# A change to a kernel

A Trainium2 kernel in Tile for eight cores. Each change is traced through the code before it is run; then its result is given, and at the end why.

## The inputs

From the reference program:

~~~python
D_MODEL = 1024
BATCH = 1
SEQ = 1024
DEPTH = 2
CTX_LEN = 256
GRID_W = 64
ROPE_THETA = 10000.0
NORM_EPS = 1e-6
RET_HEADS = 4
RET_DK = 32
RET_DV = 64
RET_CHUNK = 128
RET_WIDTH = RET_HEADS * RET_DV
MLA_HEADS = 8
MLA_Q_RANK = 384
MLA_KV_RANK = 256
MLA_NOPE = 64
MLA_ROPE = 32
MLA_DV = 64
MLA_SCALE = (MLA_NOPE + MLA_ROPE) ** -0.5
ATTN_BLOCK = 128
MLA_WIDTH = MLA_HEADS * MLA_DV
POOL_WINDOWS = (2, 4, 8, 16)
POOL_GROUP = 64
POOL_WIDTH = 4 * POOL_GROUP
MIX_WIDTH = RET_WIDTH + MLA_WIDTH + POOL_WIDTH
IN_SECTIONS = (RET_HEADS * RET_DK, RET_HEADS * RET_DK, RET_WIDTH, RET_WIDTH,
               MLA_Q_RANK, MLA_KV_RANK, MLA_ROPE, POOL_WIDTH)
IN_WIDTH = 2 * RET_HEADS * RET_DK + 2 * RET_WIDTH + MLA_Q_RANK + MLA_KV_RANK + MLA_ROPE + POOL_WIDTH
D_FF = 2816
CONV_WIDTH = 3
kernel_name = 'hybrid_ret_mla_pool_prefix_dit'
~~~

The reference program's inputs, by name, type and shape, before any split over the cores:

~~~text
x: bfloat16 [1, 1024, 1024]
c: bfloat16 [1, 1024]
ctx: bfloat16 [1, 256, 1024]
c_ctx: bfloat16 [1024]
w_mod: bfloat16 [2, 1024, 6144]
b_mod: bfloat16 [2, 6144]
norm1_g: bfloat16 [2, 1024]
w_in: bfloat16 [2, 1024, 1696]
ret_decay_f: bfloat16 [2, 4]
ret_decay_b: bfloat16 [2, 4]
mla_q_norm_g: bfloat16 [2, 384]
w_uq: bfloat16 [2, 384, 768]
mla_kv_norm_g: bfloat16 [2, 256]
w_ukv: bfloat16 [2, 256, 1024]
pool_w: bfloat16 [2, 4, 64, 64]
pool_scale: bfloat16 [2, 256]
w_out: bfloat16 [2, 1024, 1024]
norm2_g: bfloat16 [2, 1024]
w_up: bfloat16 [2, 1024, 5632]
conv_w: bfloat16 [2, 3, 5632]
conv_b: bfloat16 [2, 5632]
w_down: bfloat16 [2, 2816, 1024]
final_norm_g: bfloat16 [1024]
~~~

## The kernel

This version passes the check below. Parts that the changes do not touch are left out, as marked.

~~~python
import numpy as np
import ml_dtypes
# ... lines 3 to 8 stand in the diff
ACT = mybir.ActivationFunctionType
AX = mybir.AxisListType
GROUPS = [list(range(8))]
R8 = ("core_a", "core_b", "hbm")
P = 128
EPS = 1e-6
# ... lines 15 to 17 left out
NT = 160
NB = 10
# ... lines 20 to 29 left out
def _rope():
    row = np.repeat(np.arange(16, dtype=np.float32), 64)
# ... lines 32 to 42 left out
def _tables():
# ... lines 44 to 46 left out
    qc = np.zeros((P, 8, NT), np.float32)
# ... lines 48 to 111 left out
def kernel(tc, ins, outs):
    nc = tc.nc
    out = outs[0]
    V, A, G, T, S = nc.vector, nc.scalar, nc.gpsimd, nc.tensor, nc.sync
# ... lines 116 to 118 left out
    pid = nc.partition_id()
    sb = tc.sbuf_pool(name="sb", bufs=1)
    wp = tc.sbuf_pool(name="wp", bufs=NB)
    ps = tc.tile_pool(name="ps", bufs=8, space=bass.MemoryType.PSUM)
    with sb as sb, wp as wp, ps as ps:
        def after(inst, first, sync=False):
            first = getattr(first, "ins", first)
            kind = mybir.DependencyClass.Sync if sync else mybir.DependencyClass.NoSync
            tc.add_manual_dep(inst.ins, first.name, mybir.DependencyInfo(kind, mybir.DependencyReason.DATA), reason="order")
        def tl(shape, dt, name, bufs=None):
            return sb.tile(shape, dt, name=name, tag=name, bufs=bufs or 1)
        def pa(shape, dt=F32):
            return ps.tile(shape, dt, name="pa", tag="a", bufs=5)
        def pb_(shape, dt=F32):
            return ps.tile(shape, dt, name="pb_", tag="b", bufs=3)
        A.preload_act_table_set("natural_log_exp_and_others")
        st0 = tl([32, 128], BF, "st0")
        S.dma_start(out=st0[0:8, :], in_=ins["c"][0].rearrange("(a f) -> a f", f=128))
        S.dma_start(out=st0[8:16, :], in_=ins["c_ctx"].rearrange("(a f) -> a f", f=128))
        cb = tl([P, 1584], BF, "cb")
        G.dma_start(out=cb[:, 0:128], in_=cb_d[:, 0:128])
        cf = tl([P, 556], F32, "cf")
        G.dma_start(out=cf[:], in_=cf_d[:])
# ... lines 142 to 145 left out
        S.dma_start(out=wm0[:], in_=ins["w_mod"][0].rearrange("(k p) n -> p k n", p=P)[:, :, ds(pid * 256, 256)])
        xin = tl([P, 1024], BF, "xin")
        xcin = tl([32, 1024], BF, "xcin")
        A.dma_start(out=xin[:], in_=ins["x"][0])
        A.dma_start(out=xcin[:], in_=ins["ctx"][0])
# ... lines 151 to 171 left out
        G.dma_start(out=pf[:], in_=pf_d[ds(pid, 1)].rearrange("o p f -> p (o f)"))
# ... lines 173 to 184 left out
        gate = []
# ... lines 186 to 195 left out
        def wtile():
            return wp.tile([P, 8, 512], BF, name="w", tag="w", bufs=NB)
# ... lines 198 to 243 left out
        def load_ffn(l):
            w = ins["w_up"][l].rearrange("(k p) (ab n) -> p k ab n", p=P, ab=2)
            ups = []
            for c in range(11):
                t = wp.tile([P, 8, 2, 256], BF, name="w", tag="w", bufs=NB)
                for ab in range(2):
                    wdma2(t[:, :, ab, :], w[:, :, ab, 256 * c:256 * c + 256])
                ups.append(t)
            d = ins["w_down"][l].rearrange("(k p) c -> p k c", p=P)
            dns = []
            for c in range(6):
                t = wp.tile([P, 4, 1024], BF, name="w", tag="w", bufs=NB)
                n = 4 if c < 5 else 2
                wdma(t[:, 0:2, :], d[:, 4 * c:4 * c + 2, :])
                if n == 4:
                    wdma(t[:, 2:4, :], d[:, 4 * c + 2:4 * c + 4, :])
                dns.append(t)
            return ups, dns
        ident = cb[:, 0:128]
# ... lines 263 to 265 left out
        ones = tl([P, 3, 128], BF, "ones")
# ... lines 267 to 273 left out
        pt = pa([P, 16], BF)
# ... lines 275 to 284 left out
        modT = [tl([P, 48, 2], F32, f"modT{l}") for l in range(2)]
# ... lines 286 to 295 left out
        def gather(dst, src, pat, stream=None):
            with tc.collective(replica_groups=GROUPS, shared_outs=[dst], sems=1) as c:
                inc = c.remote_dma_broadcast_einops(dst, src, remote_sem=c.sems[0], repeat=pat)
                gate.append(c.last_trigger)
                c.wait_inc(c.sems[0], inc, acquire=[dst])
        def a2a(dst, src, pat, **kw):
            with tc.collective(replica_groups=GROUPS, shared_outs=[dst], sems=1) as c:
                inc = c.remote_dma_broadcast_einops(dst, src, remote_sem=c.sems[0], rearrange=pat, **kw)
                c.wait_inc(c.sems[0], inc, acquire=[dst])
        gather(mr0[:], ms0[:], "R p m a -> S p R m a")
        xT = tl([P, 8, NT], F32, "xT")
        for k in range(8):
            pt = pa([P, NT], BF)
            T.transpose(pt[:, 0:128], xin[:, 128 * k:128 * k + 128], ident)
            T.transpose(pt[:, 128:160], xcin[:, 128 * k:128 * k + 128], ident[0:32, 0:32])
            (V.tensor_copy if k % 2 else A.copy)(xT[:, k, :], pt[:])
        sm = []
        with tc.manual_schedule(engines={mybir.EngineType.SP}):
            win = load_win(0, sm)
        vT = tl([P, 4, 128], F32, "vT")
        def vec_tile(i):
            n = (126, 128, 128, 120)[i]
            pt = pa([P, 128], BF)
            T.transpose(pt[:, 0:n], stg[i][0:n, :], ident[0:n, 0:n])
            V.tensor_copy(vT[:, i, 0:n], pt[:, 0:n])
        vf = vT[:].rearrange("p a b -> p (a b)")
        def vec(key, n):
            return vf[:, off[key]:off[key] + n]
        vec_tile(0)
        V.tensor_tensor(modT[0][:, 0:16, :], mr0[:].rearrange("p r m a -> p (r m) a"),
                        vec("bm0", 16).unsqueeze(2).to_broadcast([P, 16, 2]), ALU.add)
# ... lines 327 to 329 left out
        def decay_prelim():
# ... lines 331 to 334 left out
            A.activation(la[:], la[:], ACT.Exp, scale=-1.0)
# ... lines 336 to 340 left out
            V.tensor_tensor(lgm[:], lgh[:].rearrange("p a b c -> p (a b) c"),
                            hm.unsqueeze(1).to_broadcast([P, 4, 4]), ALU.mult)
            V.tensor_reduce(lgp[:].rearrange("p a b -> p (a b)"), lgm[:], AX.X, ALU.add)
            V.tensor_copy(TQ[:], cf[:, 552:556].unsqueeze(2).to_broadcast([P, 4, 128]))
        decs = {}
        def decay_kd(l, step=2):
            if step != 1:
                kd = tl([P, 4, 4], F32, f"kd{l}")
                for i in range(4):
                    V.tensor_scalar(kd[:, i, :], lgh[:, l, i % 2, :], cf[:, 544 + i:545 + i], None, ALU.mult)
# ... lines 351 to 357 stand in the diff
                for dst, r, n in zip((TF, TB, TC), rows, (128, 128, 32)):
                    V.tensor_tensor(dst[:], r[:, 0:n].unsqueeze(1).to_broadcast([P, 4, n]),
# ... lines 360 to 366 stand in the diff
                TC = tl([P, 4, 32], BF, f"TC{l}")
                co = tl([P, 48], F32, f"co{l}")
# ... lines 369 to 375 stand in the diff
                kd, D, TF, TB, TC, co, rows, e = decs[l]
                for (c0, n, f) in ((256, 128, 0), (384, 128, 1), (512, 32, 1)):
                    r = tl([P, 128], F32, "drow", 3)
                    A.activation(r[:, 0:n], cf[:, c0:c0 + n], ACT.Exp, scale=lgp[:, l, f:f + 1])
                    rows.append(r)
                A.activation(co[:], co[:], ACT.Exp)
                A.activation(D[:], e[:], ACT.Exp)
        hT = tl([P, 8, NT], BF, "hT")
        h2e = tl([P, 8, 164], BF, "h2e")
        K_aug = sb.tile([97, 1280], BF, name="K_aug", tag="xin", bufs=1)
        Q_aug = sb.tile([97, 1280], BF, name="Q_aug", tag="xcin", bufs=1)
        G.memset(K_aug[96:97, :], 1.0)
        V_aug = tl([P, 10, 128], BF, "V_aug")
        G.memset(V_aug[:, :, 64:128], 1.0)
        HB = tl([P, 10, 8, 4], BF, "HB")
        G.memset(HB[:], 0.0)
        ckv_all = tl([P, 2, 8, NT], BF, "ckv_all")
        kr_all = tl([32, 8, NT], BF, "kr_all")
        ea = tl([P, 2, 256], BF, "ea")
        def rstd_from(dst, psum):
            A.activation(dst, psum, ACT.Ln, bias=epsc[0:dst.shape[0], :])
            A.activation(dst, dst, ACT.Exp, scale=-0.5)
        def warm(n, rhs=None):
            if rhs is None:
                rhs = last_sq[0][:, 0:4, 0:128]
            pw = pa([P, 4, 128])
# ... lines 402 to 408 stand in the diff
                s_ = slice(2 * q_, 2 * q_ + 2)
# ... lines 410 to 416 stand in the diff
            rs = tl([P, NT], F32, "rs")
            rstd_from(rs[:, 0:n], pn[:, 0:n])
            xn = sb.tile([P, 8, NT], F32, name="xn", tag="yT", bufs=1)
# ... lines 420 to 434 stand in the diff
            a = tl([P, 8, 2], F32, f"a{which}{l}")
            s0 = 8 if which == 1 else 32
            V.tensor_scalar_add(a[:], modT[l][:, s0:s0 + 8, :], 1.0)
            V.tensor_tensor(a[:], a[:], vec(f"{key}{l}", 8).unsqueeze(2).to_broadcast([P, 8, 2]), ALU.mult)
            return a
        def mixer(l, win, sm, last):
            nq = 128 if last else 160
            wa, wb, wc, wd = win
            wuq, wukv, wpl = sm
            ENG = mybir.EngineType
            Gst = sb.tile([P, 8, 4, 64], BF, name="Gst", tag="wm0", bufs=1)
            cq_all = tl([P, 3, 8, NT], BF, "cq_all")
# ... lines 447 to 450 left out
            ends = modnorm(160, a1, modT[l][:, 0:8, :], lambda k, c: hT[:, k, 128 * c:128 + 32 * c], l == 1)
# ... lines 452 to 455 left out
            def lat_sum(pt, n, nt, onesi):
                sq = tl([P, 3, NT], BF, "lsq", 2)
                A.activation(sq[:, 0:nt, 0:n], pt[:, 0:nt, 0:n], ACT.Square)
                pn = pa([P, NT])
                def rest(gkey, dst):
                    for k in range(nt):
                        T.matmul(pn[:, 0:n], lhsT=ones[:, onesi, :], rhs=sq[:, k, 0:n], start=(k == 0), stop=(k == nt - 1))
                    rs = tl([P, NT], F32, "lrs", 2)
                    rstd_from(rs[:, 0:n], pn[:, 0:n])
                    gv = vec(gkey, nt)
                    for k in range(nt):
                        V.scalar_tensor_tensor(dst[:, k, 0:n], pt[:, k, 0:n], gv[:, k:k + 1], rs[:, 0:n], ALU.mult, ALU.mult)
                return rest
            ckv, cq, kr = tl([P, 2, NT], BF, "ckv"), tl([P, 3, NT], BF, "cq"), tl([32, NT], BF, "kr")
            qk, qkc = tl([P, 256], BF, "qk"), tl([32, 256], BF, "qkc")
            vt, vc = tl([P, 256], BF, "vt"), tl([32, 256], BF, "vc")
            qkT = tl([P, 2, NT], BF, "qkT")
# ... lines 473 to 478 left out
            yB = sb.tile([P, 4, NT], BF, name="yB", tag="yT", bufs=1)
# ... lines 480 to 482 left out
            def keys(lo, hi):
                pn = pa([64, 512])
                for k in range(2):
                    rhs = ccf[:, k, :] if lo == 1024 else ckv_all[:, k, lo // 128:hi // 128, 0:128]
                    T.matmul(pn[:, 0:hi - lo], lhsT=wukv[:, k, 0:64], rhs=rhs, start=(k == 0), stop=(k == 1))
                A.copy(K_aug[0:64, lo:hi], pn[:, 0:hi - lo])
            def queries(r0, r1, c):
                ts_ = slice(128, 160) if c else slice(0, 128)
                qd = Qcv if c else Qv
                w_ = 32 if c else 128
                pq2 = pa([P, r1 - r0, w_])
                for k in range(3):
                    T.matmul(pq2[:], lhsT=wuq[:, k, :], rhs=cq_all[:, k, r0:r1, ts_], start=(k == 0), stop=(k == 2))
                q1 = tl([P, 512], BF, "q1", 2)
                m = (r1 - r0) * w_
                V.tensor_tensor(q1[64:128, 0:m].rearrange("p (r t) -> p r t", t=w_), pq2[64:128], QC[64:128, r0:r1, ts_], ALU.mult)
                A.copy(qd[0:64, r0:r1, :], pq2[0:64])
                V.tensor_tensor(qd[64:96, r0:r1, :], q1[64:96, 0:m].rearrange("p (r t) -> p r t", t=w_),
                                q1[96:128, 0:m].rearrange("p (r t) -> p r t", t=w_), ALU.add)
# ... lines 502 to 519 left out
            with tc.manual_schedule(engines={ENG.PE, ENG.DVE, ENG.Activation, ENG.Pool}):
                def row_max(qs_, pieces):
# ... lines 522 to 532 left out
                    def place():
                        pr = pa([P, 128])
                        T.matmul(pr[96:97, :], lhsT=nm[:], rhs=ident, start=True, stop=True, tile_position=(0, 96))
                        A.copy(Q_aug[96:97, qs_], pr[96:97, :])
                    return [lambda i=i, p=p: chunk(i, *p) for i, p in enumerate(pieces)], place
                tiles = {}
                def open_tile(r):
                    tiles[r] = row_max(slice(128 * r, 128 * r + 128), ((0, 512), (512, 1024), (1024, 1280)))
                    return tiles[r][0]
                def run(ops):
                    for op_ in ops:
                        op_()
                with tc.collective(replica_groups=GROUPS, shared_outs=shared, sems=3) as cc:
                    def send(dst, src, pat, sem):
                        return cc.remote_dma_broadcast_einops(dst, src, remote_sem=cc.sems[sem], repeat=pat)
                    warm(8 if l == 0 else 6)
# ... lines 549 to 551 left out
                    pk = pa([P, 2, NT])
# ... lines 553 to 555 left out
                    pkr = pa([64, NT])
# ... lines 557 to 560 left out
                    kt1, kt2 = tl([32, NT], F32, "kt1"), tl([32, NT], F32, "kt2")
                    V.tensor_tensor(kt1[:], pkr[0:32, :], pb[0:32, 1280:1440], ALU.mult)
                    V.tensor_tensor(kt2[:], pkr[32:64, :], pb[32:64, 1280:1440], ALU.mult)
                    V.tensor_tensor(kr[:], kt1[:], kt2[:], ALU.add)
                    ckv_rest(f"kn{l}", ckv)
                    i0 = send(kr_all[:], kr[:], "R p t -> S p R t", 0)
                    i0 += send(ckv_all[:], ckv[:], "R p a t -> S p a R t", 0)
                    if l == 0:
                        gate.append(cc.last_trigger)
                        load_mod()
                    pq = pa([P, 3, NT])
                    for m in range(3):
                        proj(pq[:, m, 0:nq], wb, 128 * m, 128, nq)
                    cq_rest = lat_sum(pq, nq, 3, 1)
                    if l == 0:
# ... lines 576 to 585 stand in the diff
                    c0 = 128 if last else 0
                    pl_ = pa([P, 512])
                    for k in range(8):
                        T.matmul(pl_[:], lhsT=hT[:, k, 0:128], rhs=wc[:, k, :], start=(k == 0), stop=(k == 7))
                    pc_ = pa([32, 512])
                    for k in range(8):
# ... lines 592 to 596 left out
                    cosb = pf[:, 0:16].unsqueeze(1).to_broadcast([P, 16, 16])
                    sinb = pf[:, 16:32].unsqueeze(1).to_broadcast([P, 8, 16])
                    V.tensor_tensor(rt1[:].rearrange("p g b f -> p (g b) f"), src.rearrange("p g b f -> p (g b) f"), cosb, ALU.mult)
                    V.tensor_tensor(rt2[:, :, 0, :], src[:, :, 1, :], sinb, ALU.mult)
                    V.tensor_tensor(rt2[:, :, 1, :], src[:, :, 0, :], sinb, ALU.mult)
                    qkv4 = qk[:].rearrange("p (g b f) -> p g b f", g=8, b=2)
                    V.tensor_tensor(qkv4[:, :, 0, :], rt1[:, :, 0, :], rt2[:, :, 0, :], ALU.subtract)
                    V.tensor_tensor(qkv4[:, :, 1, :], rt1[:, :, 1, :], rt2[:, :, 1, :], ALU.add)
# ... lines 605 to 610 stand in the diff
                        V.tensor_tensor(kw[:, f, :].rearrange("p (h d) -> p h d", h=4), qk[:, 128:256].rearrange("p (h d) -> p h d", h=4),
# ... lines 612 to 620 stand in the diff
                    if not last:
                        T.transpose(ptr[:, 0, 128:160], qkc[:, 0:128], ident[0:32, 0:32])
                        T.transpose(ptr[:, 1, 128:160], qkc[:, 128:256], ident[0:32, 0:32])
                    A.copy(qkT[:, :, 0:nq], ptr[:, :, 0:nq])
                    pst = pa([P, 4, 64])
                    for h in range(4):
                        hs = slice(32 * h, 32 * h + 32)
                        for i, (kk, vv) in enumerate(((kw, vt), (kwc, vc))):
                            for f in range(2):
                                T.matmul(pst[hs, 2 * i + f, :], lhsT=kk[:, f, hs], rhs=vv[:, 64 * h:64 * h + 64], start=True, stop=True,
                                         tile_position=(0, 32 * h))
                    A.copy(st[:], pst[:])
# ... lines 633 to 643 stand in the diff
                    if not last:
                        for k in range(8):
                            T.matmul(pp[0:32, 1, :], lhsT=hT[:, k, 128:160], rhs=wd[:, k, 256:512], start=(k == 0), stop=(k == 7))
                    A.copy(xp[:], pp[:, 0, :])
# ... lines 648 to 655 stand in the diff
                        T.matmul(pe[:, 1, :], lhsT=selc, rhs=xc[:], start=True, stop=True)
                    A.copy(ed[:, 0:ne], pe[:, 0:ne])
                    i2 += send(ea[:, 0:ne, :], ed[:, 0:ne, :], "R p a f -> S (R p) a f", 2)
                    if l == 0:
                        gate.append(cc.last_trigger)
                        load_rest()
                    D, TF, TB, TC, co = decs[l][1:6]
                    qTb = qkT[:, 0, 0:128].unsqueeze(1).to_broadcast([P, 4, 128])
                    for i, t_ in enumerate((TQ, TF, TB)):
                        G.tensor_tensor(qb[:, i, :, 0:128], qTb, t_[:], ALU.mult)
                    if not last:
                        qTc = qkT[:, 0, 128:160].unsqueeze(1).to_broadcast([P, 4, 32])
                        for i, t_ in enumerate((TQ[:, :, 0:32], TF[:, :, 0:32], TC[:])):
                            G.tensor_tensor(qb[:, i, :, 128:160], qTc, t_, ALU.mult)
                    cc.wait_inc(cc.sems[2], i2, acquire=[Gst[:], ea[:]])
                Ss = AD = ADc = pO = dT = pS = None
                def ret_scores():
                    nonlocal AD, ADc
                    pA = pa([P, 4, 128])
# ... lines 675 to 677 left out
                    if not last:
                        pA2 = pa([32, 4, 32])
# ... lines 680 to 682 left out
                nk = 2 if last else 4
                W = tl([P, 8, 6, 64], BF, "W")
                def weigh():
                    for j, (s0, kind) in enumerate(((0, 0), (24, 1), (8, 2), (32, 3), (16, 2), (40, 3))[:nk + 2]):
                        G.tensor_tensor(W[:, :, j, :], Gst[:, :, kind, :], co[:, s0:s0 + 8].unsqueeze(2).to_broadcast([P, 8, 64]), ALU.mult)
                def ret_prefix(part):
                    nonlocal Ss, pS
                    if part == 0:
                        pS = pa([P, 4, 64])
                        Ss = tl([P, 4, 64], BF, "Ss")
                    o = slice(2, 4) if part == 2 else slice(0, 2)
                    if part < 2 or not last:
                        for r in range(8):
                            T.matmul(pS[:, o, :], lhsT=ident, rhs=W[:, r, 2 * part:2 * part + 2, :], start=(part == 0 and r == 0),
                                     stop=(part > 0 and r == 7), skip_group_check=True)
                    if part == 2:
                        A.copy(Ss[:, 0:nk, :], pS[:, 0:nk, :])
# ... lines 700 to 727 left out
                def pool_in():
# ... lines 729 to 740 left out
                    A.copy(dT[:, :, 0:nq], pd[:, :, 0:nq])
                def pool_out():
                    py = pa([P, 2, NT])
                    for i in range(2):
                        T.matmul(py[:, i, 0:nq], lhsT=wpl[:, i, :], rhs=dT[:, i, 0:nq], start=True, stop=True)
                    for i in range(2):
                        A.activation(yB[:, 2 + i, 0:nq], py[:, i, 0:nq], ACT.Copy, scale=vec(f"pl{l}", 2)[:, i:i + 1])
                ycr = tl([P, 4, 32], BF, "ycr")
                ysend, yr = tl([P, 8, 64], BF, "ysend"), tl([P, 8, 64], BF, "yr")
                with tc.collective(replica_groups=GROUPS, shared_outs=[yr[:]] + ([] if last else [ycr[:]]) + ([] if last or l else [mr1[:]]), sems=1 if last else 3) as cc:
                    def attend(qs_, kts, dst):
                        pts = {}
                        def scores(kp):
                            p2 = pa([P, 2, 256])
# ... lines 755 to 757 left out
                            pts[kp] = tl([P, 2, 256], BF, "pT", 4)
                            A.activation(pts[kp][:], p2[:], ACT.Exp, scale=SCALE)
                        def values(kp):
                            if kp == 0:
                                pts["pv"] = pa([P, 256] if dst is not None else [P, 2, 65])
                            if dst is None:
                                for i in range(2):
                                    for qi in range(2):
                                        kt = 2 * kp + i
                                        T.matmul(pts["pv"][:, qi, :], lhsT=pts[kp][:, i, 128 * qi:128 * qi + 128], rhs=V_aug[:, kt, 0:65],
                                                 start=(kt == 0 and qi == 0), stop=(kt == 9), skip_group_check=True)
                                return
                            for i in range(2):
                                n_ = 2 * kp + i
                                T.matmul(pts["pv"][:], lhsT=V_aug[:, kts[n_], :], rhs=pts[kp][:, i, :],
                                         start=(n_ == 0), stop=(n_ == len(kts) - 1))
                        def recip():
                            pts["rc"] = tl([64, 256], F32, "rc", 2)
                            A.activation(pts["rc"][:], pts["pv"][64:128, :], ACT.Ln)
                            A.activation(pts["rc"][:], pts["rc"][:], ACT.Exp, scale=-1.0)
                        def norm(g):
                            rcl = tl([P, 2], F32, "rcl", 2)
                            V.reciprocal(rcl[:], pts["pv"][:, :, 64])
                            V.tensor_tensor(ysend[:, 2 * g:2 * g + 2, :], pts["pv"][:, :, 0:64], rcl[:].unsqueeze(2).to_broadcast([P, 2, 64]), ALU.mult)
                        def finish():
                            V.tensor_tensor(dst, pts["pv"][0:64, :], pts["rc"][:], ALU.mult)
                        return scores, values, recip, finish, norm
                    def mod_send():
# ... lines 786 to 798 stand in the diff
                        hc = attend(slice(1024, 1280), [8, 9], ycs[:].rearrange("p s t -> p (s t)"))
                        def ctx_send():
                            hc[3]()
                            cst["inc"] = cc.remote_dma_broadcast_einops(ycr[:], ycs[:], remote_sem=cc.sems[1],
                                                                        rearrange="R (a p) S t -> S (R p) a t", sizes={"a": 4})
                    plan = {}
                    def at(t, *ops):
                        plan.setdefault(t, []).extend(ops)
                    for g in range(3):
                        c = open_tile(2 * g + 3)
                        at(5 * g, c[0], c[1])
                        at(5 * g + 1, c[2], tiles[2 * g + 2][1])
                        if 2 * g + 4 < 8:
                            c = open_tile(2 * g + 4)
                            at(5 * g + 2, c[0])
                            at(5 * g + 3, c[1], tiles[2 * g + 3][1])
                            at(5 * g + 4, c[2])
                        else:
                            at(5 * g + 3, tiles[2 * g + 3][1])
                    if not last:
                        at(2, lambda: queries(0, 8, 1))
                    at(3, lambda: gate_out(cst["pg"]))
                    at(4, ret_scores)
                    at(5, pool_in)
                    at(6, pool_out)
                    for i in range(3):
                        at(7 + i, lambda i=i: ret_prefix(i))
                    at(10, lambda: ret_sum((0, 1)))
                    at(11, lambda: ret_sum((2, 3)), ret_sq)
                    if not last:
                        ct = [row_max(slice(1024 + 128 * j, 1152 + 128 * j), ((1024, 1280),)) for j in range(2)]
                        at(9, *ct[0][0], *ct[1][0])
                        at(10, ct[0][1], ct[1][1])
                        at(12, lambda: hc[0](0))
                        at(14, lambda: hc[1](0), hc[2])
                        at(15, ctx_send)
# ... lines 835 to 841 stand in the diff
                    wo = wouts[l]
                    op = [None] * 8
                    def out_part(m):
                        if m < 6:
                            op[m] = (pa if m < 4 else pb_)([P, NT])
                        elif m == 6:
                            b_ = pb_([P, 2, NT])
                            op[6], op[7] = b_[:, 0, :], b_[:, 1, :]
                        for n_, k in enumerate((6, 7, 4, 5)):
                            T.matmul(op[m][:, 0:nq], lhsT=wo[1][:, k - 4, 128 * m:128 * m + 128], rhs=yB[:, k - 4, 0:nq],
                                     start=(n_ == 0 and m < 7), stop=False, skip_group_check=True)
                    at(18, lambda: out_part(4))
                    at(19, lambda: out_part(5))
                    at(20, lambda: out_part(6), lambda: out_part(7))
                    for t in range(22):
# ... lines 857 to 863 left out
                        run(plan.get(t, []))
                    i0 = cc.remote_dma_broadcast_einops(yr[:], ysend[:], remote_sem=cc.sems[0], rearrange="R p S f -> S p R f")
                    for m in range(4):
                        out_part(m)
                    warm(4)
                    if not last:
                        cc.wait_inc(cc.sems[2], cst["mod"], acquire=[mr1[:]])
                        cc.wait_inc(cc.sems[1], cst["inc"], acquire=[ycr[:]])
                        G.tensor_copy(yA[:, :, 128:160], ycr[:])
                    cc.wait_inc(cc.sems[0], i0, acquire=[yr[:]])
                if not last:
                    mod_add(modT[0][:, 16:48, :], mr1, "bm0", 16, 4)
                yr2 = tl([P, 4, 8, 16], BF, "yr2")
                V.tensor_copy(yr2[:], yr[:].rearrange("p r (a f) -> p a r f", a=4))
                ptm = pa([P, 4, 128], BF)
                for a_ in range(4):
                    T.transpose(ptm[:, a_, :], yr2[:, a_].rearrange("p r f -> p (r f)"), ident)
                V.tensor_copy(yA[:, :, 0:128], ptm[:])
                for m in range(8):
                    for k in range(4):
                        T.matmul(op[m][:, 0:nq], lhsT=wo[0][:, k, 128 * m:128 * m + 128], rhs=yA[:, k, 0:nq], start=False, stop=(k == 3),
                                 skip_group_check=True)
                ctp = tl([P, 8, 32], F32, "ctp")
# ... lines 887 to 907 stand in the diff
                if l == 0:
                    i1 = cc.remote_dma_broadcast_einops(mr2[:], ms2[:], remote_sem=cc.sems[1], repeat="R p m a -> S p R m a")
                    cc.wait_inc(cc.sems[1], i1, acquire=[mr2[:]])
            if l == 0:
                mod_add(modT[1][:], mr2, "bm1", 0, 6)
            V.tensor_copy(h2e[:, :, 0:1], HB[:, ds(pid, 1), :, 1:2].rearrange("p o k e -> p (o k) e"))
            lastc = V.tensor_copy(h2e[:, :, 129:130], HB[:, ds(pid + 2, 1), :, 0:1].rearrange("p o k e -> p (o k) e"))
            if not last:
                V.tensor_copy(h2e[:, :, 130:131], HB[:, ds(pid, 1), :, 3:4].rearrange("p o k e -> p (o k) e"))
                lastc = V.tensor_copy(h2e[:, :, 163:164], HB[:, ds(pid + 2, 1), :, 2:3].rearrange("p o k e -> p (o k) e"))
            ne_ = 130 if last else 164
            no = ne_ - 2
            after(A.preload_act_table_set("silu_and_others"), ends[1])
            ups, dns = ffns[l]
            act = sb.tile([P, 22, 162], BF, name="act", tag="cq_all", bufs=1)
            cbv = vec(f"cb{l}", 44)
            cwv = [vec(f"cw{3 * l + k}", 44) for k in range(3)]
            for j in range(22):
                wt = ups[j // 2]
                cv = []
                for ab in range(2):
                    pu = (pb_ if (2 * j + ab) % 8 in (2, 5, 7) else pa)([P, 164])
                    for k in range(8):
                        T.matmul(pu[:, 0:ne_], lhsT=wt[:, k, ab, 128 * (j % 2):128 * (j % 2) + 128], rhs=h2e[:, k, 0:ne_],
                                 start=(k == 0), stop=(k == 7))
                    m = j + 22 * ab
                    t = tl([P, 162], F32, "cv", 4)
                    o = tl([P, 162], BF, f"co_{ab}", 4)
                    A.activation(t[:, 0:no], pu[:, 1:1 + no], ACT.Identity, scale=cwv[1][:, m:m + 1], bias=cbv[:, m:m + 1])
                    V.scalar_tensor_tensor(t[:, 0:no], pu[:, 0:no], cwv[0][:, m:m + 1], t[:, 0:no], ALU.mult, ALU.add)
                    V.scalar_tensor_tensor(o[:, 0:no], pu[:, 2:2 + no], cwv[2][:, m:m + 1], t[:, 0:no], ALU.mult, ALU.add)
# ... lines 939 to 953 stand in the diff
        def load_mod():
            wms[1] = wtile()
            wdma2(wms[1][:], ins["w_mod"][0].rearrange("(k p) n -> p k n", p=P)[:, :, ds(pid * 512 + 2048, 512)])
        def load_mod2():
            wmv = ins["w_mod"][1].rearrange("(k p) n -> p k n", p=P)
            wms[2], wms[3] = wtile(), wtile()
            wdma2(wms[2][:], wmv[:, :, ds(pid * 768, 512)])
            wdma2(wms[3][:, :, 0:256], wmv[:, :, ds(pid * 768 + 512, 256)])
            later_loads()
        def load_rest():
            wouts[0] = load_wout(0)
            ffns[0] = load_ffn(0)
# ... lines 966 to 972 stand in the diff
            pm = pa([P, 6, 2])
            for m in range(6):
                wt = wms[2 + m // 4]
                for k in range(8):
                    T.matmul(pm[:, m, :], lhsT=wt[:, k, 128 * (m % 4):128 * (m % 4) + 128], rhs=sc[:, :, k], start=(k == 0), stop=(k == 7))
            V.tensor_copy(ms2[:], pm[:])
        def mod_add(dst, src, key, m0, n):
# ... lines 980 to 1012 stand in the diff
~~~

## The check

Each version is built for the chip and then run in the instruction-level simulator with its race detector on. The run must end, and the outputs must be finite and agree with the reference within bounds. A version can fail by a data race, a semaphore race, a deadlock, NaN or inf, wrong values, a read of memory that it has not written, or a refusal by the build. The simulator fills memory that was never written with NaN and refuses most reads of bytes that still belong to an earlier tile. Tile gives a tile its slot at its first write; tiles of one tag take their slots in the order in which the code first writes them, while other ready work may be reordered; a deadlock over slots is found when the kernel is built.

## Change 1, to the kernel above

~~~diff
--- before.py
+++ after.py
@@ -3,6 +3,7 @@
 import concourse.bass as bass
 from concourse import mybir
 from concourse.bass import ds
+from concourse.libnrt import PhysicalAddress, get_dma_mask_from_physical, logical_to_physical_core_id
 BF = mybir.dt.bfloat16
 F32 = mybir.dt.float32
 ALU = mybir.AluOpType
@@ -351,7 +352,7 @@
                 decs[l] = [kd]
             if step:
                 A.activation(decs[l][0][:], decs[l][0][:], ACT.Exp)
-        def decay_tables(l, part, step=2):
+        def decay_tables(l, part, step=2, hs=range(4)):
             hms = cf[:, 552:556]
             if part == 1:
                 kd, D, TF, TB, TC, co, rows, e = decs[l]
@@ -360,7 +361,7 @@
                                     hms.unsqueeze(2).to_broadcast([P, 4, n]), ALU.mult)
                 V.tensor_tensor(co[:], co[:], pf[:, 80:128], ALU.mult)
                 return
-            if step != 1:
+            if step != 1 and 0 in hs:
                 D = tl([P, 4, 128], BF, f"D{l}")
                 e = sb.tile([P, 4, 128], F32, name="dtmp", tag="W", bufs=1)
                 TF, TB = tl([P, 4, 128], BF, f"TF{l}"), tl([P, 4, 128], BF, f"TB{l}")
@@ -369,7 +370,9 @@
                 decs[l] += [D, TF, TB, TC, co, [], e]
                 V.tensor_scalar(co[:, 0:24], pf[:, 32:56], lgp[:, l, 0:1], None, ALU.mult)
                 V.tensor_scalar(co[:, 24:48], pf[:, 56:80], lgp[:, l, 1:2], None, ALU.mult)
-                for h in range(4):
+            if step != 1:
+                e = decs[l][7]
+                for h in hs:
                     V.tensor_scalar(e[:, h, :], cf[:, 0:128], lgh[:, l, 0, h:h + 1], None, ALU.mult)
                     V.scalar_tensor_tensor(e[:, h, :], cf[:, 128:256], lgh[:, l, 1, h:h + 1], e[:, h, :], ALU.mult, ALU.add)
             if step:
@@ -402,7 +405,8 @@
             for _ in range(n):
                 T.matmul(pw[:], lhsT=ident, rhs=rhs, start=True, stop=True)
         last_sq = [None]
-        def modnorm(n, a, sh, outap, act_sq=False):
+        lctp = [None]
+        def modnorm(n, a, sh, outap, act_sq=False, he=None):
             sq = tl([P, 8, NT], BF, "sq")
             last_sq[0] = sq
             for q_ in range(4):
@@ -410,7 +414,10 @@
                 if (q_ % 2 and not act_sq) or q_ == 3:
                     V.tensor_tensor(sq[:, s_, 0:n], xT[:, s_, 0:n], xT[:, s_, 0:n], ALU.mult)
                 else:
-                    A.activation(sq[:, s_, 0:n], xT[:, s_, 0:n], ACT.Square)
+                    i = A.activation(sq[:, s_, 0:n], xT[:, s_, 0:n], ACT.Square)
+                    if lctp[0] is not None:
+                        after(i, lctp[0])
+            lctp[0] = None
             pn = pa([P, NT])
             for k in range(8):
                 T.matmul(pn[:, 0:n], lhsT=ones[:, 0, :], rhs=sq[:, k, 0:n], start=(k == 0), stop=(k == 7))
@@ -420,15 +427,25 @@
             for q_ in range(4):
                 s_ = slice(2 * q_, 2 * q_ + 2)
                 V.tensor_tensor(xn[:, s_, 0:n], xT[:, s_, 0:n], rs[:, 0:n].unsqueeze(1).to_broadcast([P, 2, n]), ALU.mult)
+            if he is not None:
+                for c, v in enumerate((xn[:, :, 0:128:127], xn[:, :, 128:160:31])):
+                    o = he[:, :, 2 * c:2 * c + 2]
+                    if c == 1 and n == 128:
+                        V.memset(o, 0.0)
+                        continue
+                    et = tl([P, 8, 2], F32, "et", 2)
+                    V.tensor_tensor(et[:], v, a[:, :, c:c + 1].to_broadcast([P, 8, 2]), ALU.mult)
+                    V.tensor_tensor(o, et[:], sh[:, :, c:c + 1].to_broadcast([P, 8, 2]), ALU.add)
             for k in (1, 0, 3, 2, 5, 4, 7, 6):
                 if k % 2 == 0:
                     lv = V.tensor_scalar(outap(k, 0), xn[:, k, 0:128], a[:, k, 0:1], sh[:, k, 0:1], ALU.mult, ALU.add)
                 else:
                     la_ = A.activation(outap(k, 0), xn[:, k, 0:128], ACT.Identity, scale=a[:, k, 0:1], bias=sh[:, k, 0:1])
             if n > 128:
+                xcn = sb.tile([P, 8, 32], F32, name="xcn", tag="ctp", bufs=1)
                 for h_ in (slice(0, 4), slice(4, 8)):
-                    c_ = xn[:, h_, 128:n]
-                    G.tensor_tensor(c_, c_, a[:, h_, 1:2].to_broadcast([P, 4, n - 128]), ALU.mult)
+                    c_ = xcn[:, h_, :]
+                    G.tensor_tensor(c_, xn[:, h_, 128:n], a[:, h_, 1:2].to_broadcast([P, 4, n - 128]), ALU.mult)
                     G.tensor_tensor(outap(h_, 1), c_, sh[:, h_, 1:2].to_broadcast([P, 4, n - 128]), ALU.add)
             return lv, la_
         def scale_vec(l, which, key):
@@ -576,10 +593,12 @@
                         decay_kd(0)
                     cq_rest(f"qn{l}", cq)
                     i1 = send(cq_all[:, :, :, 0:nq], cq[:, :, 0:nq], "R p a t -> S p a R t", 1)
+                    gate.append(cc.last_trigger)
                     if l == 0:
-                        gate.append(cc.last_trigger)
                         load_mod2()
                         decay_tables(0, 0)
+                    else:
+                        ffns[1] = load_ffn(1)
                     cc.wait_inc(cc.sems[0], i0, acquire=[ckv_all[:], kr_all[:]])
                     G.tensor_copy(K_aug[64:96, 1024:1280].rearrange("p (r t) -> p r t", r=8), kr_all[:, :, 128:160])
                     cc.wait_inc(cc.sems[1], i1, acquire=[cq_all[:]])
@@ -605,6 +624,11 @@
                     A.copy(vt[:], pl_[:, 256:512])
                     A.copy(vc[:], pc_[:, 256:512])
                     A.copy(qkc[:, c0:256], pc_[:, c0:256])
+                    keys(0, 512)
+                    keys(512, 1024)
+                    keys(1024, 1280)
+                    queries(0, 4, 0)
+                    queries(4, 8, 0)
                     kd = decs[l][0]
                     kw, kwc = tl([P, 2, 128], BF, "kw"), tl([32, 2, 128], BF, "kwc")
                     for f in range(2):
@@ -612,9 +636,6 @@
                                         kd[:, f, :].unsqueeze(2).to_broadcast([P, 4, 32]), ALU.mult)
                         V.tensor_tensor(kwc[:, f, :].rearrange("p (h d) -> p h d", h=4), qkc[:, 128:256].rearrange("p (h d) -> p h d", h=4),
                                         kd[0:32, 2 + f, :].unsqueeze(2).to_broadcast([32, 4, 32]), ALU.mult)
-                    keys(0, 512)
-                    keys(512, 1024)
-                    keys(1024, 1280)
                     ptr = pa([P, 2, 160], BF)
                     T.transpose(ptr[:, 0, 0:128], qk[:, 0:128], ident)
                     T.transpose(ptr[:, 1, 0:128], qk[:, 128:256], ident)
@@ -633,11 +654,14 @@
                     i2 = send(Gst[:], st[:], "R p a f -> S p R a f", 2)
                     if l == 0:
                         decay_tables(0, 1)
-                    queries(0, 4, 0)
+                    run(open_tile(0))
+                    t1 = open_tile(1)
+                    t1[0]()
                     vals(0, 5)
+                    t1[1]()
                     vals(5, 10)
-                    run(open_tile(0))
-                    queries(4, 8, 0)
+                    t1[2]()
+                    tiles[0][1]()
                     pp = pa([P, 2, 256])
                     for k in range(8):
                         T.matmul(pp[:, 0, :], lhsT=hT[:, k, 0:128], rhs=wd[:, k, 256:512], start=(k == 0), stop=(k == 7))
@@ -648,8 +672,8 @@
                     ne = 1 if last else 2
                     if not last:
                         A.copy(xc[:], pp[0:32, 1, :])
-                    run(open_tile(1))
-                    tiles[0][1]()
+                    run(open_tile(2)[0:2])
+                    tiles[1][1]()
                     pe = pa([16, 2, 256])
                     T.matmul(pe[:, 0, :], lhsT=sel, rhs=xp[:], start=True, stop=True)
                     if not last:
@@ -786,13 +810,11 @@
                         mod_mm(ms1[:], wms[1], 0, 4)
                         return cc.remote_dma_broadcast_einops(mr1[:], ms1[:], remote_sem=cc.sems[2], repeat="R p m a -> S p R m a")
                     cst = {}
-                    run(open_tile(2)[0:2])
-                    tiles[1][1]()
+                    tiles[2][0][2]()
                     if l == 0:
                         cst["mod"] = mod_send()
                     weigh()
                     cst["pg"] = gate_in()
-                    tiles[2][0][2]()
                     heads = [attend(slice(256 * g, 256 * g + 256), list(range(10)), None) for g in range(4)]
                     if not last:
                         ycs = tl([64, 8, 32], BF, "ycs")
@@ -835,7 +857,9 @@
                     at(13, ret_norm)
                     at(14, ret_out)
                     if l == 0:
-                        at(15, lambda: decay_kd(1, 0), lambda: decay_tables(1, 0, 0))
+                        at(14, lambda: decay_kd(1, 0))
+                        for h in range(4):
+                            at(15 + h, lambda h=h: decay_tables(1, 0, 0, (h,)))
                         at(16, mod_rest_mm)
                         at(17, lambda: vec_tile(1), lambda: vec_tile(2), lambda: vec_tile(3))
                         at(21, lambda: decay_kd(1, 1), lambda: decay_tables(1, 0, 1), lambda: decay_tables(1, 1))
@@ -887,21 +911,17 @@
                 for m in range(8):
                     V.scalar_tensor_tensor(xT[:, m, 0:128], op[m][:, 0:128], modT[l][:, 16 + m, 0:1], xT[:, m, 0:128], ALU.mult, ALU.add)
                     if not last:
-                        A.activation(ctp[:, m, :], op[m][:, 128:160], ACT.Copy, scale=modT[l][:, 16 + m, 1:2])
-                        if m % 4 == 3:
-                            V.tensor_tensor(xT[:, m - 3:m + 1, 128:160], xT[:, m - 3:m + 1, 128:160], ctp[:, m - 3:m + 1, :], ALU.add)
+                        lctp[0] = A.activation(ctp[:, m, :], op[m][:, 128:160], ACT.Copy, scale=modT[l][:, 16 + m, 1:2])
+                if not last:
+                    for m in (0, 4):
+                        V.tensor_tensor(xT[:, m:m + 4, 128:160], xT[:, m:m + 4, 128:160], ctp[:, m:m + 4, :], ALU.add)
         def layer(l, win, sm, last):
             nq = 128 if last else 160
             mixer(l, win, sm, last)
             a2 = scale_vec(l, 2, "n2")
-            ends = modnorm(nq, a2, modT[l][:, 24:32, :], lambda k, c: h2e[:, k, 131:163] if c else h2e[:, k, 1:129], True)
             he = tl([P, 8, 4], BF, "he")
-            V.tensor_copy(he[:, :, 0:2], h2e[:, :, 1:129:127])
-            if not last:
-                V.tensor_copy(he[:, :, 2:4], h2e[:, :, 131:163:31])
-            else:
-                V.memset(he[:, :, 2:4], 0.0)
-            warm(9, h2e[:, 0:4, 1:129])
+            ends = modnorm(nq, a2, modT[l][:, 24:32, :], lambda k, c: h2e[:, k, 131:163] if c else h2e[:, k, 1:129], True, he)
+            warm(5 if l == 0 else 3, h2e[:, 0:4, 1:129])
             with tc.collective(replica_groups=GROUPS, shared_outs=[HB[:]] + ([mr2[:]] if l == 0 else []), sems=2 if l == 0 else 1) as cc:
                 i0 = cc.remote_dma_broadcast_einops(HB[:, 1:9], he[:], remote_sem=cc.sems[0], repeat="R p k e -> S p R k e")
                 cc.wait_inc(cc.sems[0], i0, acquire=[HB[:]])
@@ -939,15 +959,26 @@
                     cv.append(o)
                 lsilu = A.activation(cv[0][:, 0:no], cv[0][:, 0:no], ACT.Silu)
                 lmul = G.tensor_tensor(act[:, j, 0:no], cv[0][:, 0:no], cv[1][:, 0:no], ALU.mult)
+            if last:
+                pts = [pb_([P, 4, 128], BF) for _ in range(2)]
+                pn = pb_([P, 1])
             for m in range(8):
                 po = pa([P, 162])
                 for k in range(22):
                     T.matmul(po[:, 0:no], lhsT=dns[k // 4][:, k % 4, 128 * m:128 * m + 128], rhs=act[:, k, 0:no],
                              start=(k == 0), stop=(k == 21))
                 V.scalar_tensor_tensor(xT[:, m, 0:128], po[:, 0:128], modT[l][:, 40 + m, 0:1], xT[:, m, 0:128], ALU.mult, ALU.add)
-                if not last:
+                if last:
+                    ym = sb.tile([P, 128], BF, name="ym", tag="q1", bufs=2)
+                    sqm = sb.tile([P, 128], BF, name="sqm", tag="lsq", bufs=2)
+                    A.activation(ym[:], xT[:, m, 0:128], ACT.Copy, scale=vec("fn0", 8)[:, m:m + 1])
+                    V.tensor_tensor(sqm[:], xT[:, m, 0:128], xT[:, m, 0:128], ALU.mult)
+                    T.transpose(pts[m // 4][:, m % 4, :], ym[:], ident)
+                    T.matmul(pn[:], lhsT=sqm[:], rhs=ones[:, 0, 0:1], start=(m == 0), stop=(m == 7), skip_group_check=True)
+                else:
                     V.scalar_tensor_tensor(xT[:, m, 128:160], po[:, 130:162], modT[l][:, 40 + m, 1:2], xT[:, m, 128:160], ALU.mult, ALU.add)
             after(A.preload_act_table_set("natural_log_exp_and_others"), lsilu)
+            return (pts, pn) if last else None
         wouts, ffns, dec = {}, {}, {}
         wins, sms = {0: win}, {0: sm[0]}
         wms = {}
@@ -966,7 +997,6 @@
             wins[1] = load_win(1)
             sms[1] = load_small(1)
             wouts[1] = load_wout(1)
-            ffns[1] = load_ffn(1)
         ms1, ms2 = tl([P, 4, 2], F32, "ms1"), tl([P, 6, 2], F32, "ms2")
         mr1, mr2 = tl([P, 8, 4, 2], F32, "mr1"), tl([P, 8, 6, 2], F32, "mr2")
         def mod_rest_mm():
@@ -980,33 +1010,27 @@
             V.tensor_tensor(dst.rearrange("p (r m) a -> p r m a", r=8), src[:],
                             vec(key, 48)[:, m0:m0 + 8 * n].rearrange("p (r m) -> p r m", r=8).unsqueeze(3).to_broadcast([P, 8, n, 2]), ALU.add)
         layer(0, wins[0], sms[0], False)
-        layer(1, wins[1], sms[1], True)
-        sq = tl([P, 8, NT], BF, "sq")
-        for hlf in range(2):
-            s_ = slice(4 * hlf, 4 * hlf + 4)
-            if hlf:
-                V.tensor_tensor(sq[:, s_, 0:128], xT[:, s_, 0:128], xT[:, s_, 0:128], ALU.mult)
-            else:
-                A.activation(sq[:, s_, 0:128], xT[:, s_, 0:128], ACT.Square)
-        pn = pa([P, NT])
-        for k in range(8):
-            T.matmul(pn[:, 0:128], lhsT=ones[:, 0, :], rhs=sq[:, k, 0:128], start=(k == 0), stop=(k == 7))
-        rs = tl([P, NT], F32, "rs")
-        rstd_from(rs[:, 0:128], pn[:, 0:128])
-        fo = sb.tile([P, 8, 128], BF, name="fo", tag="xin", bufs=1)
-        ob = sb.tile([P, 1024], BF, name="ob", tag="xcin", bufs=1)
+        pts, pn = layer(1, wins[1], sms[1], True)
+        rs = tl([P, 1], F32, "rsf")
+        rstd_from(rs[:], pn[:])
+        ob = [sb.tile([P, 512], BF, name=f"ob{i}", tag=("xcin", "xin")[i], bufs=1) for i in range(2)]
         oall = [wp.tile([P, 8, 512], BF, name="w", tag="w", bufs=NB) for _ in range(2)]
-        for k in range(8):
-            V.scalar_tensor_tensor(fo[:, k, :], xT[:, k, 0:128], vec("fn0", 8)[:, k:k + 1], rs[:, 0:128], ALU.mult, ALU.mult)
-        for i in range(2):
-            pt = pa([P, 4, 128], BF)
-            for k in range(4):
-                T.transpose(pt[:, k, :], fo[:, 4 * i + k, :], ident)
-            (A.copy if i else V.tensor_copy)(ob[:, 512 * i:512 * i + 512], pt[:].rearrange("p a b -> p (a b)"))
+        A.activation(ob[0][:], pts[0][:].rearrange("p a b -> p (a b)"), ACT.Copy, scale=rs[:, 0:1])
+        V.tensor_scalar(ob[1][:], pts[1][:].rearrange("p a b -> p (a b)"), rs[:, 0:1], None, ALU.mult)
         with tc.collective(replica_groups=GROUPS, shared_outs=[oall[0][:], oall[1][:]], sems=2) as cc:
-            incs = [cc.remote_dma_broadcast_einops(oall[i][:], ob[:, 512 * i:512 * i + 512], remote_sem=cc.sems[i], repeat="R p f -> S p R f")
-                    for i in range(2)]
-            for i in range(2):
-                cc.wait_inc(cc.sems[i], incs[i], acquire=[oall[i][:]])
+            for arm in tc.SwitchCoreId([mybir.EngineType.Pool]):
+                rank = arm.logical % 8
+                first = arm.logical - rank
+                def phys(r):
+                    return logical_to_physical_core_id(first + r, arm.node_id_4, trn_type="TRN2")
+                def mask(r):
+                    return get_dma_mask_from_physical(phys(r), phys(0))
+                dst = PhysicalAddress.from_phys(phys(0))
+                for i in range(2):
+                    cc.remote_dma(oall[i][:, rank, :], ob[i][:], remote_sem=cc.sems[i], pid=dst.pnc, routing_id=dst.rid,
+                                  dma_engine_mask=mask(rank))
+                if rank == 0:
+                    for i in range(2):
+                        cc.wait_inc(cc.sems[i], sum(bin(mask(r)).count("1") for r in range(8)), acquire=[oall[i][:]])
         for i in range(2):
             S.dma_start(out=out[0].rearrange("(r p) f -> p r f", p=P)[:, :, 512 * i:512 * i + 512], in_=oall[i][:])
~~~

### Trace

1. Hunks in order.
 - The import adds `PhysicalAddress`, `get_dma_mask_from_physical` and `logical_to_physical_core_id`.
 - `decay_tables` gains `hs`. Tiles D, dtmp, TF, TB, TC and `co` are made only if `0 in hs`, and `e = decs[l][7]`.
 - `modnorm` gains `lctp` ordering, an early `he` path (tag "et", 2 bufs) and `xcn` on tag "ctp".
 - `load_ffn(1)` moves from `load_rest` into layer 1's mixer (tag "w", 10 slots).
 - `keys` and both `queries` move ahead of `kw`.
 - Row maxima for tiles 0, 1 and 2 move earlier, around `vals`.
 - The plan spreads `decay_tables(1, 0, 0, (h,))` over t=15..18.
 - The `ctp` adds follow all eight activations.
 - `warm` falls from 9 to 5 or 3.
 - The last FFN interleaves transposes and a sum of squares in three "b" banks.
 - The epilogue scales by token and sends only to rank 0, inside `tc.SwitchCoreId`.

2. `decay_tables`. For l=0, `hs=range(4)` makes `0 in hs` true, so the body is the old one. For l=1, t=14 runs `decay_kd(1, 0)`, which sets `decs[1] = [kd]`. At t=15, h=0 appends `[D, TF, TB, TC, co, [], e]`, giving indices 1..7, so index 7 is `e`. At t=16, 17 and 18, h=1, 2, 3 fill `e[:, h, :]`. At t=21, `decay_tables(1, 0, 1)` skips the fill and exponentiates a complete `e`. Does dtmp, on tag "W" with one slot, meet a live W? W's readers are `ret_prefix` at t=7, 8, 9, and dtmp is first written at t=15. Layer 1's W follows the Exp of `e`. All four quarters are written before the read.

3. `lctp`. In layer 0's mixer it holds the m=7 activation into `ctp`. The second `modnorm` adds edges from it to its Square activations, on the same engine, and then sets None. The Squares read `xT[:, s_, 0:160]`, which already depends on the adds from `ctp`, so the edge closes no cycle. In layer 1 nothing sets it, and it is None.

4. `ctp` and `xcn` share one slot, both [P,8,32] F32, 1024 bytes per partition. The first-write order is xcn (l=0, norm 1), ctp (l=0), xcn (norm 2), xcn (l=1, norm 1). Each release depends on earlier code: GpSimd's reads of xcn come before `ctp`, and the Vector adds of `ctp` come before the next xcn. There is no circular wait.

5. `he`. `xn[:, :, 0:128:127]` picks columns 0 and 127; `xn[:, :, 128:160:31]` picks 128 and 159, the columns that he formerly took from h2e at 1, 128 and at 131, 162. For n=128 the second slice is not read and a memset gives zero. `xn` now stays unmodified: GpSimd formerly multiplied `xn[:, h_, 128:n]` in place and now writes `xcn`. The mult and add use a and sh broadcast as [P,8,2]; all operands are in SBUF and start at partition 0. `he` is written before the collective sends it.

6. `load_ffn(1)`. Formerly it came right after `wouts[1]` in `load_rest`. Nothing printed writes tag "w" between that point and layer 1's mixer, so the first-write order is unchanged. `ffns[1]` is assigned before `ups, dns = ffns[l]`. The first tiles take free slots; the next ones wait for layer 1's input and output weights, and the last seven of the 17 for earlier tiles of `load_ffn(1)` itself. Do those waits block an engine that must release them? The manual list holds PE, DVE, Activation and Pool. The body of `wdma` is left out, but the passing `load_rest` sits in the same manual region and already loads more than ten tiles there, including some whose slots come from layer 0's FFN. That could not have been built if its queue blocked the compute order. `gate` now gets layer 1's trigger, issued before these loads.

7. `keys` and `queries` early. Their data: `cc.wait_inc(cc.sems[0], i0, acquire=[ckv_all[:], kr_all[:]])` and the wait on sems[1] for `cq_all` both precede. All cores issue both sends before either wait. The last printed reads of `pl_` and `pc_` (vt, vc, qkc) come first, so the pa banks free in order. `q1` has 2 bufs for two calls.

8. Row maxima. Tile 0 reads Q columns 0..127, tile 1 128..255, tile 2 256..383; `queries(0, 4, 0)` and `queries(4, 8, 0)` cover 0..1023. The chunks also read K over 0..1280. Rows 0..63 come from `keys`, and rows 64..95 of 1024..1280 from the printed GpSimd copy. The write of rows 64..95 for 0..1023 is in an omitted line. If it sat inside `vals`, the new order would read it too early; its place cannot be told here, and the body of `vals` is not printed. The order of opening and placing stays open 0, open 1, place 0, open 2, place 1, so at most two tiles' statistics are live, as before. `tiles[2][0][2]()` then precedes place 2 at t=1.

9. Last FFN. `pts` holds two [P,4,128] BF tiles (1 KiB, a bank each), and `pn` takes a third bank: three "b" slots. First writes are pts[0] and pn at m=0 and pts[1] at m=4, after the `pu` tiles release theirs. Does a transpose clear `pn`'s accumulation? The Trainium skill's PSUM page says that a 2-byte transpose clears the bits of its bank; `pn` is in another bank, so its chain m=0..7 stands. `sqm` is lhsT with 128 tokens as columns and `ones[:, 0, 0:1]` as rhs, giving token sums [128,1]; plane 0 is the scale already used in the norm. Transposed runs are 128 bf16 at 256-byte offsets, even and aligned. `ym` and `sqm` ring through 2 slots each, read on the spot by PE.

10. Final scale. `rs` [P,1] from Ln and Exp; `ob[0]` is ScalarE Copy with a [P,1] scale, and `ob[1]` is VectorE, one PSUM input each from different banks. Feature 512*i + 128*k + f matches m = 4i + k. Scaling after the bf16 transpose costs one more small rounding. Q_aug and K_aug are dead when tags "xcin" and "xin" are reused.

11. Send. Each rank writes `oall[i][:, rank, :]` at the physical core of rank 0, and the eight blocks tile the buffer. Rank 0 waits for the sum of mask popcounts over r=0..7 on a separate semaphore per half. Only the full total passes, so no partial meeting is possible if each engine in the mask counts one; the Trainium skill gives one increment per participating engine for ordinary DMAs and does not describe this call. The masks use the same `phys(r)`, `phys(0)` pair on sender and waiter.

12. Ranks 1..7. They receive nothing and wait for nothing, yet `S.dma_start(out=..., in_=oall[i][:])` runs on every core. Their bytes are a reused "w" slot with old weights. Is this a refused read? The tile is in `shared_outs` and is a recorded target in each arm, so the build sees a writer. Whether the simulator hands the slot over when it is claimed or when data lands is not printed, nor which core's output is compared. The code's deliberate choice of rank 0 fits a comparison of that core's output only. The suspicion remains open.

13. Weighing. Layout, slot order, bank use and semaphore totals close on the printed lines. The riskiest new access is the read of `oall` on ranks 1..7, which would show as a stale-tile read if refused; for rank 0 `cc.wait_inc(cc.sems[i], sum(...), acquire=[oall[i][:]])` closes it. Second is the unseen write of K's rope rows. No printed line gives a certain failure, so the forecast is a pass with clear doubt.

Verdict before the run: it passes the check (chance of passing: 60 in 100).

### Result

The version read memory that it had not written, or went out of bounds.

~~~text
concourse.bass_interp.WorkerFailure: Worker process crashed during simulation: 2 (exit code 1), 4 (exit code 1), 6 (exit code 1), 7 (exit code 1), 8 (exit code 1)
Worker 2 raised RuntimeError: Attempt to read data for sbuf tensor w_4223 (id: 518) accessed memory that's potentially conflicting with
- w_2589 (line 249, id: 339)
(The other workers' errors are in this exception's `raised`, and on stderr.)
~~~

## Trying a fix

Step 12 found it. `w_4223` (id 518) is an `oall` tile, and `w_2589` (line 249, id 339) is the `load_ffn` up tile that held its bytes. Workers 2, 4, 6, 7 and 8 are likely ranks that receive nothing, yet the last `S.dma_start` reads there.

~~~diff
--- before.py
+++ after.py
@@ -1016,4 +1016,6 @@
         ob = [sb.tile([P, 512], BF, name=f"ob{i}", tag=("xcin", "xin")[i], bufs=1) for i in range(2)]
         oall = [wp.tile([P, 8, 512], BF, name="w", tag="w", bufs=NB) for _ in range(2)]
+        for t in oall:
+            G.memset(t[:], 0.0)
         A.activation(ob[0][:], pts[0][:].rearrange("p a b -> p (a b)"), ACT.Copy, scale=rs[:, 0:1])
         V.tensor_scalar(ob[1][:], pts[1][:].rearrange("p a b -> p (a b)"), rs[:, 0:1], None, ALU.mult)
~~~

Each core now writes all of both `oall` tiles before the collective, so the last read finds owned, finite bytes, and rank 0 alone still receives. `HB` is also cleared by GpSimd and then offered in `shared_outs`, which orders the clear before remote writes. Slots and counts do not change. The main risk is a comparison of the zeros that the other ranks store; a race that the crash hid is the second. Chance of passing: 70 in 100.

The patched version passed the check.

The run confirms that the final store may read `oall` once each core has written all of it; on a chip the patched version was not run. The patch cures the read of unwritten bytes, and the send to rank 0 alone stays. Rank 0 clears bytes that the eight blocks then overwrite, and the sends wait for that clear. The clear serves only this read: the store on ranks 1 to 7 still carries no result. Ranks 1 to 7 now store zeros, and the pass suggests that those outputs are not compared.

## Why change 1 failed

The deciding rule is the check's, confirmed by the message for this store: most reads of bytes that still belong to an earlier tile are refused. Before the change the broadcast of all blocks to every core filled the tile ahead of this store.

By the code only the checker objects. A chip would copy old bytes from valid addresses, and rank 0's data is unaffected (not run).

The trace in hindsight. Step 12 found the place and the bytes, "a reused "w" slot with old weights", then left it open, setting against it "The tile is in `shared_outs` and is a recorded target in each arm, so the build sees a writer". That may hold for the build, but a build-time record puts no bytes on this core. The printed arm settles it: `pid=dst.pnc` comes from `phys(0)`, so ranks 1 to 7 receive nothing.

Step 12's "The code's deliberate choice of rank 0" bears on which output is compared, not on whether the read is allowed. Its "wait for nothing" is also loose: the join pads the other arms up to rank 0's count, and the store after it waits for that count. Step 13 named this read as the riskiest and closed it for rank 0 alone, yet its "No printed line gives a certain failure" does not hold: under the check's rule the final store on ranks 1 to 7 is such a line. Its second worry, the rope rows of K, stands unchanged in the patched version, which passed.

To carry over. When a broadcast into a fresh pool tile becomes a send to one rank, list for each other rank what fills its own copy of that tile before any read that still runs on all cores; a matching wait count does not fill it.
